# A change to a kernel

A Trainium2 kernel in raw Bass. Each change is traced through the code before it is run; then its result is given, and at the end why.

## The inputs

From the reference program:

~~~python
D_MODEL = 1024
BATCH = 1
SEQ = 256
DEPTH = 1
CHUNK = 64
HEAD_DIM = 64
N_HEADS_SB = 4
N_HEADS_CH = 8
CONV_CH = 256
CONV_WIDTH = 3
N_PREV_CHUNKS = 8
BAND = (N_PREV_CHUNKS + 1) * CHUNK
REL_CLIP = 128
Q_BLOCK = 128
D_SB = N_HEADS_SB * HEAD_DIM
D_CH = N_HEADS_CH * HEAD_DIM
D_MIX = D_SB + D_CH + CONV_CH
D_IN = 3 * D_SB + 3 * D_CH + 3 * CONV_CH
N_OUT_GROUPS = D_MIX // HEAD_DIM
D_FF = ((8 * D_MODEL // 3 + 255) // 256) * 256
EPS = 1e-6
GMLP_WIDTH = 768
GMLP_GROUPS = 4
GMLP_GROUP_DIM = GMLP_WIDTH // GMLP_GROUPS
GMLP_CHUNK = 128
HEADS_PER_GROUP = 4
DILATED_GROUPS = ((128, 1), (512, 4), (2048, 16))
N_ATTN_GROUPS = 3
N_ATTN_HEADS = N_ATTN_GROUPS * HEADS_PER_GROUP
ATTN_WIDTH = N_ATTN_HEADS * HEAD_DIM
ATTN_OUT_WIDTH = HEADS_PER_GROUP * HEAD_DIM
ATTN_BLOCK = 128
ROPE_THETA = 500000.0
ROT_DIM = HEAD_DIM // 4
N_BRANCHES = 2
IN_WIDTH = 2 * GMLP_WIDTH + 3 * ATTN_WIDTH + N_BRANCHES * D_MODEL
D_FF_2 = 2816
_drawn_inputs = setup_inputs
def setup_inputs(seed=0):
    out = dict(first_inputs(seed))
    for name, value in second_inputs(seed + 1).items():
        if name != "x":
            out[name + "_2"] = value
    return out
def setup_inputs(seed=0):
    import zlib
    import numpy as np
    out = dict(_drawn_inputs(seed))
    spreads = {}
    factors = {'q_norm_w': 4.219,
     'k_norm_w': 5.337,
     'out_norm_w': 3.388,
     'ffn_norm_w': 4.665,
     'mix_norm_g_2': 7.198,
     'gmlp_norm_g_2': 27.676,
     'ffn_norm_g_2': 16.537,
     'conv_b_2': 47.222,
     'final_norm_g_2': 8.111,
     'b_spatial_2': 3.419}
    for name, (base, spread) in spreads.items():
        noise = np.random.default_rng([zlib.crc32(name.encode()), seed]).standard_normal(out[name].shape)
        drawn = base * np.exp(spread * noise) if base else spread * noise
        out[name] = __import__('jax').numpy.asarray(drawn.astype(out[name].dtype))
    for name, factor in factors.items():
        out[name] = (out[name] * factor).astype(out[name].dtype)
    return out
~~~

## The kernel

This version passes the check below. Parts that the changes do not touch are left out, as marked.

~~~python
import concourse.bass as bass
from concourse import mybir
import numpy as np
F32 = mybir.dt.float32
F32R = mybir.dt.float32r
I32 = mybir.dt.int32
ALU = mybir.AluOpType
ACT = mybir.ActivationFunctionType
AX = mybir.AxisListType
D = 1024
FF = 2816
NF = FF // 128
KT = D // 128
EPS = 1e-6
# ... lines 15 to 18 left out
UNIT = 1024
XT = 264
# ... lines 21 to 26 left out
V_ON, V_QK, V_CW, V_GG, V_C2, V_CB, V_N = 0, 8, 10, 16, 22, 88, 110
# ... lines 28 to 57 left out
        units.append([(name, k, c0, 128) for k in range(KT)])
    def groups(name, cols):
        for c0, w in cols:
# ... lines 61 to 74 left out
    for c0 in CONV_COLS:
# ... lines 76 to 93 left out
class Queue:
    def __init__(self, sem):
        self.sem, self.count, self.ops, self.seen = sem, 0, [], {}
    def wait(self, *tokens):
        for sem, value in tokens:
            if self.seen.get(sem.name, 0) < value:
                self.seen[sem.name] = value
                self.ops.append((None, sem, value))
    def __call__(self, fn, *tokens, inc=True):
        self.wait(*tokens)
        self.ops.append([fn, inc])
        if inc:
            self.count += 1
            return (self.sem, self.count)
    def mark(self):
        if not self.ops[-1][1]:
            self.ops[-1][1] = True
            self.count += 1
        return (self.sem, self.count)
    def dma(self, sem, value, fn, *tokens):
        self.wait(*tokens)
        self.ops.append((fn, sem))
        return (sem, value)
    def play(self, eng):
        for op in self.ops:
            if op[0] is None:
                eng.wait_ge(op[1], op[2])
            elif op[1] is True:
                op[0](eng).then_inc(self.sem, 1)
# ... lines 123 to 126 left out
def two_block_program(nc, T, out):
    units = weight_units()
    NU = len(units)
    NR, NH, LA = 4, 7, 5
    def at(off, name, shape, dt=F32):
        return nc.alloc_sbuf_tensor_at(name, shape, dt, offset=off)
    class Arena:
        def __init__(self, lo, hi=229360):
# ... lines 135 to 144 left out
    M = Arena(16512)
    vec = M("vec", [128, V_N])
# ... lines 147 to 162 left out
    xb_h, xb_l = xb[:, :, 0, :], xb[:, :, 1, :]
# ... lines 164 to 172 left out
    pb = [nc.alloc_psum_tensor(f"bank{i}", [128, 512], F32) for i in range(8)]
    def semaphore(name):
        return nc.alloc_semaphore(f"s_{name}")
    sraw = [semaphore(f"raw{i}") for i in range(NR)]
    P, A, V, G = [Queue(semaphore(n)) for n in ("pe", "act", "dve", "pool")]
    S = Queue(None)
    def mm(o, l, r, start, stop, *w, inc=False):
        return P(lambda e: e.matmul(o, l, r, start=start, stop=stop), *w, inc=inc)
# ... lines 181 to 184 left out
    def tr(o, i):
        P(lambda e: e.transpose(o, i, ident[:, :]), id_tok, inc=False)
    def act(o, i, f, *w, **kw):
        return A(lambda e: e.activation(o, i, f, **kw), *w)
    def copy(o, i, *w, **kw):
        return act(o, i, ACT.Copy, *w, **kw)
    def vcopy(o, i, *w):
        return V(lambda e: e.tensor_copy(o, i), *w)
    def tt(q, o, a, b, op, *w):
        return q(lambda e: e.tensor_tensor(out=o, in0=a, in1=b, op=op), *w)
    def ts(q, o, a, s1, s2, op0, op1, *w):
        if op1 is None:
            return q(lambda e: e.tensor_scalar(o, a, s1, None, op0=op0), *w)
        return q(lambda e: e.tensor_scalar(o, a, s1, s2, op0=op0, op1=op1), *w)
    def stt(o, a, s, b, op0, op1, *w):
        return V(lambda e: e.scalar_tensor_tensor(out=o, in0=a, scalar=s, in1=b, op0=op0, op1=op1), *w)
    def rsum(o, i, *w):
        return V(lambda e: e.tensor_reduce(o, i, AX.X, ALU.add), *w)
    def reciprocal(o, i, *w):
        return V(lambda e: e.reciprocal(o, i), *w)
    def low(o, src, hi, *w):
        return tt(V, o, src, hi.bitcast(F32), ALU.subtract, *w)
    def low_gain(o, src, gain, hi, *w):
        return stt(o, src, gain, hi.bitcast(F32), ALU.mult, ALU.subtract, *w)
    def memset(o, v, *w):
        return G(lambda e: e.memset(o, v), *w)
    def select(o, pattern, op, fill, base, cm, *w):
        return G(lambda e: e.affine_select(out=o, in_=o, compare_op=op, fill=fill, base=base,
                                           pattern=pattern, channel_multiplier=cm), *w)
    def inv_sqrt(o, i, n, *w):
        return tt(G, o, i, half[:, 0:n], ALU.pow, half_tok, *w)
    def flat(ap):
        return ap.rearrange("p a b -> p (a b)")
    def by64(ap):
        return ap.rearrange("p (g d) -> p g d", d=64)
    def over64(ap):
        return ap.unsqueeze(2).broadcast_to([128, ap.shape[1], 64])
    weights = {"split": 0, "load": 0, "unit": 0, "hold": False}
# ... lines 223 to 234 left out
    def load_unit(u):
        c, o = u // 2, slice(u % 2 * UNIT, u % 2 * UNIT + UNIT)
        raw_tok[u] = S.dma(semaphore(f"unit{u}"), 16, lambda e: e.dma_start(raw[c][:, o], T["w"][c - 2][:, o]))
        weights["load"] = c + 1
    def split_half(u, i):
        o = slice(i * 512, i * 512 + 512)
        src = first[:, 2 * u + i, XT:XT + 512]
        h, l = whi[u][:, o], wlo[u][:, o]
        whi_tok[u, i] = copy(h, src, first_tok[2 * u + i])
        wlo_tok[u, i] = wlo_tok[u] = low(l, src, h, whi_tok[u, i])
        weights["split"] = u + 1
    def split_to(u):
        while weights["split"] <= min(u, NU - 1) and not weights["hold"]:
            n = weights["split"]
# ... lines 249 to 251 left out
            src = raw[c % NR][:, (n % 2) * UNIT:(n % 2 + 1) * UNIT]
            h, l = whi[n % NH][:, :], wlo[n % NH][:, :]
            used_before = [wfree[n - NH]] if n >= NH else []
            whi_tok[n] = copy(h, src, raw_tok[n], *used_before)
            wlo_tok[n] = low(l, src, h, whi_tok[n])
            weights["split"] += 1
# ... lines 258 to 263 left out
    def later(fn):
        pending.append(fn)
# ... lines 266 to 270 left out
    def unit(u):
        split_to(u + LA)
        run_pending()
        P.wait(wlo_tok[u])
        return whi[u % NH], wlo[u % NH]
    def release(u):
        wfree[u] = P.mark()
        return wfree[u]
    bank_free = {i: [] for i in range(8)}
    def token_unit(u, ts_, xh, xl, banks, ready):
        h, l = unit(u)
        w = units[u][0][3]
        for t in ts_:
            for i, (_, k, _, _) in enumerate(units[u]):
# ... lines 285 to 287 left out
    def feature_unit(u, bank, x, ready):
        h, l = unit(u)
        for k in range(KT):
            mm(pb[bank][:, :], h[:, k * 128:k * 128 + 128], flat(x[:, k, :, :]), k == 0, False,
               *(bank_free[bank] if k == 0 else []), *ready(k))
        for k in range(KT):
            mm(pb[bank][:, 0:256], l[:, k * 128:k * 128 + 128], x[:, k, 0, :], False, k == KT - 1)
        return release(u)
    def join(o, bank, p, *w):
        a = copy(o, pb[bank][:, 256:512], p, *w)
        v = tt(V, o, pb[bank][:, 0:256], o, ALU.add, a)
        bank_free[bank] = [v]
        return v
    acc_tok = {}
    def out_unit(u, ts_, lh, ll, first, last, *w, halves=(0, 1)):
        h, l = unit(u)
        for t in ts_:
            for hf in halves:
# ... lines 306 to 309 left out
                if last:
                    acc_tok[t, hf] = P.mark()
# ... lines 312 to 318 left out
    def add_norm(t, slot, name, to):
        sqs = []
        for hf in range(2):
            bank = 4 + 2 * t + hf
            c = slice(hf * 512, hf * 512 + 512)
            v = tt(V, xres[:, t, c], pb[bank][:, :], xres[:, t, c], ALU.add, acc_tok[t, hf], *norm_tok["x"])
            bank_free[bank] = [v]
            sqs.append(act(to[:, c], xres[:, t, c], ACT.Square, v, *norm_tok[f"xn{hf}"], scale=1.0 / 32,
                           accum_out=ss[:, 2 * t + hf:2 * t + hf + 1]))
        norm_tok["x"] = [sqs[1]]
        g = ts(G, mean[:, t:t + 1], ss[:, 2 * t:2 * t + 1], ss[:, 2 * t + 1:2 * t + 2], EPS, ALU.add, ALU.add, sqs[1])
        g = inv_sqrt(rstd[:, t:t + 1], mean[:, t:t + 1], 1, g)
        for hf in range(2):
            c = slice(hf * 512, hf * 512 + 512)
            norm_tok[t, hf] = stt(to[:, c], xres[:, t, c], rstd[:, t:t + 1], gains[slot][:, c], ALU.mult, ALU.mult,
                                  g, gain_tok[name])
    def norm_transposes(t, dh, dl):
        for hf in range(2):
            bank = 2 + hf
            P.wait(norm_tok[t, hf], *bank_free[bank])
            for i in range(4):
                c = hf * 512 + i * 128
                tr(pb[bank][:, i * 128:i * 128 + 128], xn[:, c:c + 128])
            p = P.mark()
            norm_tok[f"xn{hf}"] = [p]
            src = pb[bank][:, :].rearrange("p (k t) -> p k t", k=4)
            oh = dh[:, 4 * hf:4 * hf + 4, t * 128:t * 128 + 128]
            ol = dl[:, 4 * hf:4 * hf + 4, t * 128:t * 128 + 128]
            a = copy(oh, src, p, *norm_tok["dst"])
            v = low(ol, src, oh, a)
# ... lines 349 to 352 left out
    def held_out(held, slot, name, dst):
        n = len(held)
        for i, (u, lh, ll, w) in enumerate(held):
            weights["hold"] = i >= n - 2
            out_unit(u, (0,), lh, ll, False, i == n - 1, *w)
        if dst is None:
            return last_out(held, slot, name)
        add_norm(0, slot, name, xn)
        for i, (u, lh, ll, w) in enumerate(held):
            if i == n - 1 and dst is not None:
# ... lines 363 to 369 left out
    def last_out(held, slot, name):
        gain = gains[slot]
        def squares(t, n, c, *w):
            return act(junk[:, c], xres[:, t, c], ACT.Square, *w, scale=1.0 / 32, accum_out=ss[:, n:n + 1])
        v, sqs = [], []
        for hf in range(2):
            c = slice(hf * 512, hf * 512 + 512)
            v.append(tt(V, xres[:, 0, c], pb[4 + hf][:, :], xres[:, 0, c], ALU.add, acc_tok[0, hf], *norm_tok["x"]))
            sqs.append(squares(0, hf, c, v[hf]))
        for hf in range(2):
            c = slice(hf * 512, hf * 512 + 512)
            product = tt(V, xn[:, c], xres[:, 0, c], gain[:, c], ALU.mult, v[hf], gain_tok[name], *norm_tok[f"xn{hf}"])
        g = ts(G, mean[:, 0:1], ss[:, 0:1], ss[:, 1:2], EPS, ALU.add, ALU.add, *sqs)
        g = inv_sqrt(rstd[:, 0:1], mean[:, 0:1], 1, g)
        for hf in range(2):
            c = slice(hf * 512, hf * 512 + 512)
            norm_tok[0, hf] = copy(xn[:, c], xn[:, c], g, product, scale=rstd[:, 0:1])
        sqs, v = [], []
        for n, (bank, c0, c1) in enumerate(((6, 0, 512), (7, 512, 768), (0, 768, 1024))):
            c = slice(c0, c1)
            for i, (u, lh, ll, w) in enumerate(held):
                h, l = unit(u)
                mm3(pb[bank][:, 0:c1 - c0], lh[:, 128:256], ll[:, 128:256], h[:, c], l[:, c], n == 2 and i == 0,
                    i == HOLD - 1, *(bank_free[bank] if n == 2 else []), *w)
            added = slice(c0, D) if n == 1 else c
            v.append(tt(V, xres[:, 1, added], pb[bank][:, 0:added.stop - c0], xres[:, 1, added], ALU.add, P.mark(),
                        *norm_tok["x"]))
            if n < 2:
                sqs.append(squares(1, 2 + n, c, v[n]))
                tt(V, last[:, c], xres[:, 1, c], gain[:, c], ALU.mult, v[n])
            else:
                most = ts(G, ss[:, 5:6], ss[:, 2:3], ss[:, 3:4], EPS, ALU.add, ALU.add, *sqs)
                total = V(lambda e: e.tensor_tensor_reduce(
                    junk[:, c], xres[:, 1, c], xres[:, 1, c], 1.0 / D, ss[:, 5:6], ALU.mult, ALU.add, mean[:, 1:2]),
                    v[n], most)
                product = tt(V, last[:, c], xres[:, 1, c], gain[:, c], ALU.mult)
        g = inv_sqrt(rstd[:, 1:2], mean[:, 1:2], 1, total)
        norm_tok[1, 0] = ts(V, last[:, 0:LAST], last[:, 0:LAST], rstd[:, 1:2], None, ALU.mult, None, g, product)
        norm_tok[1, 1] = copy(last[:, LAST:D], last[:, LAST:D], g, product, scale=rstd[:, 1:2])
    ld = {n: semaphore(n) for n in ("vec", "x", "bias", "ws", "bb", "pos")}
    first_tok = [S.dma(semaphore(f"first{k}"), 16, lambda e, k=k: e.dma_start(first[:, k, :], T["first"][k]))
                 for k in range(KT)]
    vec_tok = S.dma(ld["vec"], 16, lambda e: e.dma_start(vec[:, :], T["vec"]))
    for u in range(4, 2 * NR):
        load_unit(u)
    load_to(NR + 1)
    half_tok = memset(half[:, :], -0.5)
    one_tok = memset(ones[:, :], 1.0)
# ... lines 418 to 423 stand in the diff
    qb = N("qb", [128, 2, 512])
# ... lines 425 to 430 stand in the diff
    ktb = N("ktb", [128, 4, 256])
    bias = N("bias", [128, 8, 256])
    sbmask = N("sbmask", [128, 3, 128])
    tri_r = N("tri_r", [128, 128], F32R)
    negs_r = N("negs_r", [128, 128], F32R)
    dgr = N("dgr", [128, 2, 128])
    rbc = N("rbc", [128, 256])
    r2bc = N("r2bc", [128, 256])
    wk_at = (N.lo + 511) // 512 * 512
# ... lines 440 to 449 stand in the diff
    den = N("den", [128, 16])
    rden = N("rden", [128, 16])
    cva = at(qb_at, "cva", [128, 2, 256])
    cvh = at(qb_at + 2048, "cvh", [128, 2, 256])
    cvy = at(kb_at, "cvy", [128, 2, 256])
    g = memset(tri[:, :], -1.0)
    g = select(tri[:, :], [[-1, 128]], ALU.is_gt, 0.0, 0, 1, g)
# ... lines 457 to 462 stand in the diff
    g = tt(G, qkg[:, :], vec[:, V_QK:V_QK + 1], vec[:, V_QK + 1:V_QK + 2], ALU.mult, vec_tok)
    qkg_tok = ts(G, qkg[:, :], qkg[:, :], 0.125, None, ALU.mult, None, g)
    P.wait(one_tok)
    for _ in range(WARM):
        mm(pb[6][:, 0:128], ones[:, :], ones[:, :], True, True)
    A(lambda e: e.preload_act_table_set("natural_log_exp_and_others"), inc=False)
    xtok, xhi_tok = {}, {}
    for k in range(KT):
        x, gn = first[:, k, 0:256], first[:, k, 256:257]
        xhi_tok[k] = copy(xa_h[:, k, :], x, first_tok[k], scale=gn)
        xtok[k] = low_gain(xa_l[:, k, :], x, gn, xa_h[:, k, :], xhi_tok[k])
        split_half(k // 2, k % 2)
    def first_group(w, banks):
        for k in range(KT):
            u, o = k // 2, slice(k % 2 * 512, k % 2 * 512 + 512)
            h, l = whi[u][:, o], wlo[u][:, o]
            parts = ((xa_h, h, (xhi_tok[k], whi_tok[u, k % 2])), (xa_l, h, (xtok[k],)), (xa_h, l, (wlo_tok[u, k % 2],)))
            for i, (x, m, toks) in enumerate(parts):
                for t in range(2):
                    mm(pb[banks[t]][:, :], x[:, k, t * 128:t * 128 + 128], m, k == 0 and i == 0, k == KT - 1 and i == 2, *toks)
            if k % 2 == 1:
                release(u)
                split_to(LA + 1)
    def square_sum(i):
        k = 4 * i
        a = act(xsq[:, k:k + 4, :], first[:, k:k + 4, 0:256], ACT.Square)
        v = tt(V, xsq[:, k:k + 2, :], xsq[:, k:k + 2, :], xsq[:, k + 2:k + 4, :], ALU.add, a)
        return tt(V, xsq[:, k, :], xsq[:, k, :], xsq[:, k + 1, :], ALU.add, v)
    sq_tok = []
    split_to(4)
    for i in range(2):
        sq_tok.append(square_sum(i))
    sq_tok.append(tt(V, xsq[:, 0, :], xsq[:, 0, :], xsq[:, 4, :], ALU.add, *sq_tok))
    split_to(LA + 1)
    def rms_1():
        P.wait(sq_tok[2], one_tok)
        for t in range(2):
            mm(pb[7][:, t:t + 1], xsq[:, 0, t * 128:t * 128 + 128], ones[:, 0:1], True, True)
        v = ts(V, mean[:, 0:2], pb[7][:, 0:2], 1.0 / D, EPS, ALU.mult, ALU.add, P.mark())
        bank_free[7] = [v]
        return inv_sqrt(rstd[:, 0:2], mean[:, 0:2], 2, v)
    sb = {}
    def sb_transposes():
        P.wait(*sb["qk"])
        for half_, bank in ((0, 4), (1, 5)):
            for b in range(2):
                for t in range(2):
                    c, i = b * 256 + t * 128, half_ * 256 + b * 128
                    tr(pb[bank][:, c:c + 128], qa[:, t, i:i + 128])
            p = P.mark()
            if half_ == 0:
                sb["qT"] = copy(flat(qta[:, :, :]), pb[bank][:, :], p, scale=0.125)
                bank_free[bank] = [sb["qT"]]
            else:
                sb["kT"] = vcopy(flat(kta[:, :, :]), pb[bank][:, :], p)
                bank_free[bank] = [sb["kT"]]
    def sb_scores(b):
        scored = []
        for i in range(2):
            q, k, bank = qta[64 * i:64 * i + 64, b, :], kta[64 * i:64 * i + 64, b, :], 4 + i
            mm(pb[bank][:, 0:256], k[:, 0:128], q, True, True, sb["qT"], sb["kT"], *bank_free[bank])
            scored.append(mm(pb[bank][:, 256:384], k[:, 128:256], q[:, 128:256], True, True, inc=True))
        for i in range(2):
            zm, sp, _, _ = wk[4 * i:4 * i + 4]
            v = tt(V, zm[:, :], pb[4 + i][:, 0:384], flat(sbmask[:, :, :]), ALU.add, scored[i], sbm_tok,
                   *sb.get(("out", 2 * b + i - 2), []))
            bank_free[4 + i] = [v]
            a = act(sp[:, :], zm[:, :], ACT.Abs, v)
            a = act(sp[:, :], sp[:, :], ACT.Exp, a, scale=-1.0)
            sb["sp", 2 * b + i] = act(sp[:, :], sp[:, :], ACT.Ln, a, bias=1.0)
        for i in range(2):
            zm, sp, L, gm = wk[4 * i:4 * i + 4]
            sb["L", 2 * b + i] = stt(L[:, :], zm[:, :], 0.0, sp[:, :], ALU.max, ALU.add, sb["sp", 2 * b + i])
            sb["g", 2 * b + i] = stt(gm[:, :], zm[:, :], 0.0, sp[:, :], ALU.min, ALU.subtract)
    def sb_parts(b):
        for i in range(2):
            h, L = 2 * b + i, wk[4 * i + 2]
            sb["Lh", h] = copy(L_h[i][:, :], L[:, :], sb["L", h], sb["g", h])
        for i in range(2):
            h, L = 2 * b + i, wk[4 * i + 2]
            sb["Ll", h] = low(L_l[i][:, :], L[:, :], L_h[i][:, :], sb["Lh", h])
    def sb_after(b):
        for i in range(2):
            h, gm, bank = 2 * b + i, wk[4 * i + 3], 4 + i
            o, hi, lo = pb[bank], L_h[i], L_l[i]
            mm(o[:, 0:384], tri_r[:, :], hi[:, :], True, False, sb["Lh", h], tri_tok, neg_tok, *bank_free[bank])
            mm(o[:, 128:256], negs_r[:, :], hi[:, 256:384], False, False)
            mm(o[:, 0:384], tri_r[:, :], lo[:, :], False, False, sb["Ll", h])
            p = mm(o[:, 128:256], negs_r[:, :], lo[:, 256:384], False, True, inc=True)
# ... lines 552 to 598 stand in the diff
        g = []
        def roots():
            for t in range(2):
                v = rsum(m[:, 8 * t:8 * t + 8], by64(sq[t][:, :]), a[t])
                sq_free[t] = [v]
            g.append(inv_sqrt(r, m, 16, ts(G, m, m, EPS, None, ALU.add, None, v)))
        def scaled():
            return [tt(V, by64(x[:, t, :]), by64(x[:, t, :]), over64(r[:, 8 * t:8 * t + 8]), ALU.mult, *g)
                    for t in range(2)]
        return roots, scaled
    def ch_transposes(src, dst, toks, what):
        P.wait(*toks)
        for hf in range(2):
            bank = 4 + hf
            P.wait(*bank_free[bank])
            for b in range(2):
                for t in range(2):
                    c, i = b * 256 + t * 128, (2 * hf + b) * 128
                    tr(pb[bank][:, c:c + 128], src[:, t, i:i + 128])
            p = P.mark()
            d = flat(dst[:, 2 * hf:2 * hf + 2, :])
            if what == "qT":
                ch[what, hf] = copy(d, pb[bank][:, :], p, qkg_tok, scale=qkg[:, 0:1])
            else:
                ch[what, hf] = vcopy(d, pb[bank][:, :], p)
            bank_free[bank] = [ch[what, hf]]
    def ch_score(h):
        b, p0, bank, s = h // 2, 64 * (h % 2), 4 + h % 2, wk[h % 4]
        used_before = ch["T", h - 4] if h >= 4 else sb["out", 2] + sb["out", 3]
        q, k = qtb[p0:p0 + 64, b, :], ktb[p0:p0 + 64, b, :]
        mm(pb[bank][:, 0:256], q[:, 128:256], k, True, True, ch["qT", b // 2], ch["kT", b // 2], *bank_free[bank])
        p = mm(pb[bank][:, 256:384], q[:, 0:128], k[:, 0:128], True, True, inc=True)
        for c0, c1, m0, t in ((0, 256, 0, 1), (256, 384, 128, 0)):
            i = (h // 4) * 8 + t * 4 + h % 4
            v = V(lambda e, c0=c0, c1=c1, m0=m0, i=i: e.tensor_tensor_reduce(
                s[:, c0:c1], pb[bank][:, c0:c1], bias[:, h, m0:256], -1.0, BIG, ALU.add, ALU.min,
                nmx[:, i:i + 1]), p, bias_tok, *used_before)
# ... lines 636 to 660 stand in the diff
        v = tt(V, cvh[:, ft, :], cvh[:, ft, :], r2bc[:, :], ALU.mult, v, cv["r2bc"])
        w = [vec[:, V_CW + ft * 3 + j:V_CW + ft * 3 + j + 1] for j in range(3)]
        v = ts(V, cvy[:, ft, :], cvh[:, ft, :], w[2], None, ALU.mult, None, v)
        v = stt(cvy[:, ft, 1:256], cvh[:, ft, 0:255], w[1], cvy[:, ft, 1:256], ALU.mult, ALU.add, v)
        v = stt(cvy[:, ft, 2:256], cvh[:, ft, 0:254], w[0], cvy[:, ft, 2:256], ALU.mult, ALU.add, v)
        cv["y", ft] = tt(V, cvy[:, ft, :], cvy[:, ft, :], rbc[:, :], ALU.mult, v)
    def conv_unit(n):
        bank, ft = n % 2, n // 2 if n < 4 else n - 4
        p = feature_unit(next_units(1)[0], bank, xa, lambda k: [])
        if n in (0, 2):
            join(cva[:, ft, :], bank, p)
        elif n in (1, 3):
            v = join(cvh[:, ft, :], bank, p)
            cv["h", ft] = v
        else:
            v = join(cvh[:, ft, :], bank, p, cv["y", ft])
            cv["out"] = tt(V, cvy[:, ft, :], cvh[:, ft, :], cvy[:, ft, :], ALU.mult, v)
    def rstd_rows():
        for t in range(2):
            v = ts(V, dgr[:, t, :], ident[:, :], rstd[:, t:t + 1], -1.0, ALU.mult, ALU.mult, id_tok, *rstd_tok)
        parts = []
        def split():
            parts.append(copy(dgr_h[:, :], flat(dgr[:, :, :]), v))
            parts.append(low(dgr_l[:, :], flat(dgr[:, :, :]), dgr_h[:, :], parts[0]))
        later(split)
        def rows():
            P.wait(*parts, neg_tok, *bank_free[7])
            mm(pb[7][:, 0:256], negs_r[:, :], dgr_h[:, :], True, False)
            mm(pb[7][:, 0:256], negs_r[:, :], dgr_l[:, :], False, True)
            a = copy(rbc[:, :], pb[7][:, 0:256], P.mark())
            bank_free[7] = [a]
            cv["r2bc"] = act(r2bc[:, :], rbc[:, :], ACT.Square, a)
        return rows
    def group_1(i, dst):
        w = GROUPS_1[i][1]
        banks = (2 * (i % 2), 2 * (i % 2) + 1)
        for u in next_units(w // 128):
# ... lines 698 to 704 left out
            if i == 1 and not rstd_tok:
                rstd_tok.append(rms_1())
                sb["qk"] = [ts(V, qa[:, t, :], qa[:, t, :], rstd[:, t:t + 1], None, ALU.mult, None, group_tok[0][t],
                               *rstd_tok) for t in range(2)]
            if u == weights["unit"] - 1:
                toks = []
                for t in range(2):
                    scaled = {"scale": rstd[:, t:t + 1]} if i else {}
                    a = copy(dst[:, t, 0:w], pb[banks[t]][:, 0:w], p, *rstd_tok, **scaled)
                    bank_free[banks[t]] = [a]
                    toks.append(a)
                group_tok[i] = toks
            yield
    group_tok = {}
    rstd_tok = []
    for _ in group_1(0, qa):
        pass
    for _ in group_1(1, va):
        pass
    sb["v"] = group_tok[1]
    spread = rstd_rows()
    bias_ld = S.dma(ld["bias"], 16, lambda e: e.dma_start(bias[:, :, :], T["bias"]))
    bias_tok = memset(bias[0:64, :, 192:256], -BIG, bias_ld)
    for n, _ in enumerate(group_1(2, qb)):
        if n == 0:
            sb_transposes()
        elif n == 1:
            sb_scores(0)
            later(lambda: sb_parts(0))
    q_roots, q_scaled = head_norm(qb, group_tok[2], 0)
    q_roots()
    for n, _ in enumerate(group_1(3, kb)):
        if n == 0:
            spread()
# ... lines 739 to 745 stand in the diff
            qn = q_scaled()
    k_roots, k_scaled = head_norm(kb, group_tok[3], 1)
    for n, _ in enumerate(group_1(4, vb)):
        if n == 0:
# ... lines 750 to 830 stand in the diff
        arena = Arena(phase)
        hh = [arena(f"hh{name}{i}", [128, 256], F32R) for i in range(6)]
        hl = [arena(f"hl{name}{i}", [128, 256], F32R) for i in range(6)]
        hx = [arena(f"hx{name}{i}", [128, 256]) for i in range(2)]
        ga = [arena(f"ga{name}{i}", [128, 256]) for i in range(2)]
        ux = [arena(f"ux{name}{i}", [128, 512]) for i in range(2)]
        uf = arena(f"uf{name}", [128, 4, 256])
        gr = [arena(f"gr{name}{i}", [128, 256]) for i in range(2)] if activation is conv_gelu else ga
        plan = [(what, f, next_units({"up": 4, "gu": 2, "g": 1, "dn": 1}[what])) for what, f in ffn_steps()]
        done, htok, utok, g_tok, x_tok, finish_gate = {}, {}, [], {}, {}, {}
        def gate(f, p):
            v = join(gr[f % 2][:, :], gate_bank(f), p)
            later(lambda: gate_after(f, v))
        def gate_after(f, v):
            g_tok[f], finish_gate[f] = activation(f, ga[f % 2], gr[f % 2], v)
            if f < 4:
                later(lambda: product(f, uf[:, f, :], *utok))
        def up(f, p):
            g = finish_gate[f]()
            v = join(hx[f % 2][:, :], gate_bank(f) + 1, p, htok[f - 2])
            x_tok[f] = tt(V, hx[f % 2][:, :], hx[f % 2][:, :], ga[f % 2][:, :], ALU.mult, v, g)
            later(lambda: split_product(f))
        def product(f, u, *w):
            g = finish_gate[f]()
            x_tok[f] = tt(V, hx[f % 2][:, :], u, ga[f % 2][:, :], ALU.mult, g, *w)
            split_product(f)
        def split_product(f):
            x, h, l = hx[f % 2][:, :], hh[f % 6][:, :], hl[f % 6][:, :]
            a = copy(h, x, x_tok[f], *([done[f - 6]] if f >= 6 else []))
            htok[f] = low(l, x, h, a)
# ... lines 861 to 863 left out
        def down(f):
            return hh[f % 6], hl[f % 6], [htok[f]]
        def ready(k, t=1):
            return [norm_tok["T", t, k // 4]]
        def up_transposes():
            for i in range(2):
                P.wait(*xtoks, *bank_free[i])
                for f in range(2):
                    for t in range(2):
                        c = f * 256 + t * 128
                        tr(pb[i][:, c:c + 128], ux[t][:, (2 * i + f) * 128:(2 * i + f) * 128 + 128])
                utok.append(copy(flat(uf[:, 2 * i:2 * i + 2, :]), pb[i][:, :], P.mark()))
                bank_free[i] = [utok[i]]
        us, xtoks = plan[0][2], []
        for t in range(2):
            for n, u in enumerate(us):
# ... lines 880 to 884 left out
            xtoks.append(copy(ux[t][:, :], pb[t][:, :], P.mark()))
# ... lines 886 to 905 left out
    def conv_gelu(f, g, raw_g, v):
        w = [vec[:, V_C2 + 3 * f + j:V_C2 + 3 * f + j + 1] for j in range(3)]
        a = act(g[:, :], raw_g[:, :], ACT.Identity, v, scale=w[2], bias=vec[:, V_CB + f:V_CB + f + 1])
        v = stt(g[:, 1:256], raw_g[:, 0:255], w[1], g[:, 1:256], ALU.mult, ALU.add, a)
        v = stt(g[:, 2:256], raw_g[:, 0:254], w[0], g[:, 2:256], ALU.mult, ALU.add, v)
# ... lines 911 to 922 left out
    G.wait(*after_mix)
    ws_tok = select(ws[:, :, :], [[0, 4], [1, 128]], ALU.is_ge, 0.0, 0, -1, ws_ld)
    g = G(lambda e: e.iota(dist_i[:, :], [[-1, 256]], base=128, channel_multiplier=1))
    g = G(lambda e: e.tensor_copy(dist[:, :], dist_i[:, :]), g)
    memset(dmask[:, 0, :], 0.0)
    for i, step in ((1, 4.0), (2, 16.0)):
        r = ts(G, rnd[:, :], dist[:, :], 1.0 / step, MAGIC, ALU.mult, ALU.add, g)
        r = ts(G, rnd[:, :], rnd[:, :], MAGIC, step, ALU.subtract, ALU.mult, r)
        r = tt(G, rnd[:, :], rnd[:, :], dist[:, :], ALU.subtract, r)
        r = ts(G, rnd[:, :], rnd[:, :], 0.0, -BIG, ALU.is_equal, ALU.mult, r)
        g = ts(G, dmask[:, i, :], rnd[:, :], BIG, None, ALU.add, None, r)
# ... lines 934 to 938 left out
    def step(o, a, s1, s2, op0, op1=None, *w):
        return ts(G, o, a, s1, s2, op0, op1, *w, (G.sem, G.count))
    def plus(o, a, b, op=ALU.add):
        return tt(G, o, a, b, op, (G.sem, G.count))
    def nearest(o, a, scale):
        step(o, a, scale, MAGIC, ALU.mult, ALU.add)
# ... lines 945 to 948 left out
    G(lambda e: e.tensor_copy(posf, pos_i[:, :]), pos_tok)
# ... lines 950 to 958 left out
    parts = ((m1, 8), (h0, 16), (h1, 24))
    step(big, m1, 0.0, None, ALU.mult)
    step(small, m1, 0.0, None, ALU.mult)
    for b, v in parts:
        hi, lo = split_angle(v)
        take(big, big, b, -hi)
        take(small, small, b, -lo)
# ... lines 966 to 980 left out
    ang_tok = [step(c_, c_, TWO_PI / 4, None, ALU.add)]
    def sines(f):
        if f == 12:
            a = act(rope[:, :, 0, :].rearrange("p t i -> p i t"), ang[:, 1, :].rearrange("p (i t) -> p i t", t=2),
                    ACT.Sin, *ang_tok)
            rope_tok.append(a)
            a = act(rope[:, :, 1, :].rearrange("p t i -> p i t"), ang[:, 0, :].rearrange("p (i t) -> p i t", t=2),
                    ACT.Sin)
            rope_tok.append(a)
    rope_tok = []
    ffn(xa, silu, 1, "mix_norm_g_2", (xb_h, xb_l), sines)
    load_gain(1, "final_norm_g_2", norm_tok[1, 0], norm_tok[1, 1])
    qtok = at(xa_at, "qtok", [128, 2, 768])
    ktok = at(xa_at + 6144, "ktok", [128, 2, 768])
    N = Arena(C.lo)
    qt = N("qt", [128, 6, 256])
    kt = N("kt", [128, 6, 256])
    sc = [N(f"sc{i}", [128, 768]) for i in range(2)]
    pt = [N(f"pt{i}", [128, 768]) for i in range(2)]
    K = Arena(C.lo)
# ... lines 1001 to 1005 left out
    N.lo = max(N.lo, K.lo)
# ... lines 1007 to 1018 left out
    def group_2(i, dst, c0, func=ACT.Copy):
# ... lines 1020 to 1022 left out
        if i == 0:
            for n, u in enumerate(us):
                if n == 3:
                    norm_transposes(1, xb_h, xb_l)
                token_unit(u, (0,), xb_h, xb_l, banks, ready_x)
        for u in us:
            token_unit(u, (1,) if i == 0 else (0, 1), xb_h, xb_l, banks, ready_x)
            p = release(u)
            if u == us[-1]:
                done[i] = []
                for t in range(2):
                    a = act(dst[:, t, c0:c0 + w], pb[banks[t]][:, 0:w], func, p)
                    bank_free[banks[t]] = [a]
                    done[i].append(a)
            yield
    rotated = []
    def rotate(x, toks, h0=0, h1=12):
        n, r = h1 - h0, list(rotated)
        for t in range(2):
            x3 = by64(x[:, t, :])[:, h0:h1, :]
# ... lines 1043 to 1045 left out
            for j, (a, b) in enumerate(((x1, cos), (x2, sin), (x1, sin), (x2, cos))):
                g = tt(G, m[j], a, b, ALU.mult, *toks, *rope_tok, *r)
            tt(G, x1, m[0], m[1], ALU.subtract, g)
            g = tt(G, x2, m[2], m[3], ALU.add)
# ... lines 1050 to 1052 left out
    def qk_transposes(src, dst, b, bank, toks, scale):
        P.wait(*toks, *bank_free[bank])
        for i in range(2):
            for t in range(2):
                tr(pb[bank][:, i * 256 + t * 128:i * 256 + t * 128 + 128], src[:, t, (b + i) * 128:(b + i) * 128 + 128])
# ... lines 1058 to 1062 left out
        bank_free[bank] = [r]
# ... lines 1064 to 1066 left out
    def dl_scores(m):
# ... lines 1068 to 1076 left out
        for i in range(2):
            s, b0, b1, n = sc[i], 4 + 2 * i, 5 + 2 * i, 2 * m + i
            m0, m1 = dmin[:, 2 * n:2 * n + 1], dmin[:, 2 * n + 1:2 * n + 2]
            den, inv = dden[:, n:n + 1], drec[:, n:n + 1]
# ... lines 1081 to 1094 left out
        for i in range(2):
            a, den, inv = dl["e", m, i]
            v = reciprocal(inv, den, a)
            dl["p", m, i] = ts(V, sc[i][:, 0:3 * w], sc[i][:, 0:3 * w], inv, None, ALU.mult, None, v)
    def dl_probs(m):
        t = STEPS[m][1]
        nb = 6 if t else 3
        for i in range(2):
            P.wait(dl["p", m, i])
            for bank, b0, b1 in ((4 + 2 * i, 0, min(nb, 4)), (5 + 2 * i, 4, nb)):
                if b0 >= b1:
                    continue
                P.wait(*bank_free[bank])
# ... lines 1108 to 1127 left out
    def dl_finish():
        o, src = xa_h[:, 6:8, :], pb[3][:, :].rearrange("p (k t) -> p k t", k=2)
        a = copy(o, src, *dl["out", 3])
        branch_tok.append(low(xa_l[:, 6:8, :], src, o, a))
        bank_free[3] = [branch_tok[-1]]
# ... lines 1133 to 1142 left out
    def token_mix(i, toks):
        bank = 4 + i
        P.wait(ws_tok, *toks, *bank_free[bank])
# ... lines 1146 to 1156 left out
    def token_gelu(i):
        pair = flat(uT[:, 2 * i:2 * i + 2, :])
        gelu_tok[i] = act(pair, pair, ACT.Gelu, u_tok[i])
    def token_read(i):
        bank, y = 4 + i, yy[i]
# ... lines 1162 to 1166 left out
        bank_free[bank] = [v]
# ... lines 1168 to 1171 left out
    def token_split(i):
        o, src = xa_h[:, 2 * i:2 * i + 2, :], yy[i][:, :].rearrange("p (k t) -> p k t", k=2)
# ... lines 1174 to 1179 left out
    for i, (dst, c0) in enumerate(((qtok, 0), (qtok, 512))):
# ... lines 1181 to 1229 left out
        later(lambda i=i: token_read(i))
    for i in range(2):
        later(lambda i=i: token_product(i))
# ... lines 1233 to 1247 left out
    def merge(d):
        u = next_units(1)[0]
        h, l = unit(u)
        P.wait(*branch_tok)
# ... lines 1252 to 1282 left out
    for t in range(2):
        for hf in range(2):
            c = slice(hf * 512, hf * 512 + 512) if t == 0 else (slice(0, LAST), slice(LAST, D))[hf]
            s = semaphore(f"out{t}{hf}")
            src = (xn if t == 0 else last)[:, c]
            ends.append((A if t == 1 and hf == 1 else S).dma(
                s, 16, lambda e, src=src, t=t, c=c: e.dma_start(out[:, t, c], src), norm_tok[t, hf]))
    S.wait(*ends)
# ... lines 1291 to 1308 left out
def host_layout(I):
# ... lines 1310 to 1315 left out
        for name, k, c0, n in pieces:
# ... lines 1317 to 1329 left out
    vec = np.concatenate([tiles(I["out_norm_w"][0]), qk, taps1,
# ... lines 1331 to 1359 left out
~~~

## The check

Each version is built for the chip and then run in the instruction-level simulator with its race detector on. The run must end, and the outputs must be finite and agree with the reference within bounds. A version can fail by a data race, a semaphore race, a deadlock, NaN or inf, wrong values, a read of memory that it has not written, or a refusal by the build. The simulator fills memory that was never written with NaN and refuses most reads of bytes that still belong to an earlier tile. The race detector takes semaphore waits and drains, with what follows from them, as order. Queue order serves between TensorE's matmuls and transposes, except in the row-tile case below; on another engine it does not order a compute instruction's write after an earlier compute instruction's read, whatever the distance. It also counts as data races, when nothing orders them, two engines on one PSUM bank and 32-partition quadrant, reads included; two matmuls from different row tiles of one tiling mode into one bank and quadrant; and two Pool instructions in which different Q7 cores both read or both write the same 16 partitions, the cores being counted from each operand's start partition. A wait on an engine's compute instruction covers its earlier compute instructions. Most reads of SBUF or PSUM bytes last written under another tensor's name are refused, padding included.

## Change 1, to the kernel above

~~~diff
--- before.py
+++ after.py
@@ -418,6 +418,7 @@
     g = memset(ident[:, :], 0.0)
     id_tok = select(ident[:, :], [[-1, 128]], ALU.not_equal, 1.0, 0, 1, g)
     N = Arena(phase)
+    qa_at = N.lo
     qa = N("qa", [128, 2, 512])
     va = N("va", [128, 2, 256])
     qb_at = N.lo
@@ -425,6 +426,7 @@
     kb_at = N.lo
     kb = N("kb", [128, 2, 512])
     vb = N("vb", [128, 2, 512])
+    qta_at = N.lo
     qta = N("qta", [128, 2, 256])
     kta = N("kta", [128, 2, 256])
     qtb = N("qtb", [128, 4, 256])
@@ -440,10 +442,13 @@
     tri, negs = [at(wk_at + 512 * i, n, [128, 128]) for i, n in enumerate(("tri", "negs"))]
     wk = [N(f"wk{i}", [128, 384]) for i in range(8)]
     L_h, L_l = [[at(wk_at + (4 * i + j) * 1536, f"L{j}{i}", [128, 384], F32R) for i in range(2)] for j in range(2)]
+    blk = at(wk_at + 1024, "blk", [128, 128])
     dgr_h, dgr_l = [at(N.lo + 1024 * i, f"dgr{p}", [128, 256], F32R) for i, p in enumerate("hl")]
     yt = [N(f"yt{i}", [128, 512]) for i in range(2)]
     sq = [N(f"sq{i}", [128, 512]) for i in range(2)]
-    st = N("st", [128, 4, 16])
+    blk_r = N("blk_r", [128, 128], F32R)
+    eps = N("eps", [128, 1])
+    parts_sq = [[at(o + 2048 * j, f"sq{p}{o}", [128, 512], F32R) for j, p in enumerate("hl")] for o in (qa_at, qta_at)]
     hst = N("hst", [128, 2, 2, 16])
     qkg = N("qkg", [128, 1])
     nmx = N("nmx", [128, 16])
@@ -457,6 +462,11 @@
     tri_tok = G(lambda e: e.tensor_copy(tri_r[:, :], tri[:, :]), g)
     g = memset(negs[:, :], -1.0)
     neg_tok = G(lambda e: e.tensor_copy(negs_r[:, :], negs[:, :]), g)
+    memset(blk[:, :], 0.0)
+    memset(blk[0:64, 0:64], 1.0, (G.sem, G.count))
+    g = memset(blk[64:128, 64:128], 1.0)
+    blk_tok = G(lambda e: e.tensor_copy(blk_r[:, :], blk[:, :]), g)
+    eps_tok = memset(eps[:, :], EPS)
     g = memset(sbmask[:, :, :], 0.0)
     select(sbmask[:, 0, :], [[1, 128]], ALU.is_gt, -BIG, 0, -1, g)
     sbm_tok = select(sbmask[:, 2, :], [[1, 128]], ALU.is_gt, -BIG, 0, -1)
@@ -552,47 +562,49 @@
             v = tt(V, gm[:, :], o[:, 0:384], gm[:, :], ALU.add, p, sb["g", h])
             bank_free[bank] = [v]
             sb["w", h] = act(gm[:, :], gm[:, :], ACT.Exp, v)
-    def sb_out(h):
-        gm = wk[4 * (h % 2) + 3]
-        c = slice(h * 64, h * 64 + 64)
-        o0, o1 = pb[7][:, h * 64:h * 64 + 64], pb[7][:, 256 + h * 64:256 + h * 64 + 64]
-        mm(o0, gm[:, 0:128], va[:, 0, c], True, True, sb["w", h], *sb["v"], *bank_free[7])
-        mm(o1, gm[:, 128:256], va[:, 0, c], True, False)
-        sb["out", h] = [mm(o1, gm[:, 256:384], va[:, 1, c], False, True, inc=True)]
+    def sb_out(b):
+        for k in range(2):
+            for i in range(2):
+                h, gm = 2 * b + i, wk[4 * i + 3]
+                o = pb[7][64 * i:64 * i + 64, 256 * b + 128 * k:256 * b + 256]
+                mm(o, va[:, k, h * 64:h * 64 + 64], gm[:, 256 * k:256 + 128 * k], k == 0, k == 1,
+                   sb["w", h], *sb["v"], *bank_free[7])
+        sb["out", 2 * b] = sb["out", 2 * b + 1] = [P.mark()]
     finishes = [0]
-    sq_free, ytok = {0: [], 1: []}, {}
-    def finish(bank, kt, ptok, den_col=None, den_tok=None):
+    set_free, ytok = {0: [], 1: []}, {}
+    def finish(y, ybank, kt, ytoks, sbank):
         n = finishes[0]
         finishes[0] += 1
-        y, s2, m8, r8 = yt[n % 2], sq[n % 2], st[:, n, 0:8], st[:, n, 8:16]
-        src, stok = pb[bank][:, :], ptok
-        if den_tok is not None:
-            stok = tt(V, by64(y[:, :]), by64(src), over64(rden[:, den_col:den_col + 8]), ALU.mult, ptok, den_tok)
-            src = y[:, :]
-        g, v = [], []
-        def roots():
-            a = act(s2[:, :], src, ACT.Square, stok, *sq_free[n % 2], scale=0.125)
-            sums = rsum(m8, by64(s2[:, :]), a)
-            sq_free[n % 2] = [sums]
-            g.append(inv_sqrt(r8, m8, 8, ts(G, m8, m8, EPS, None, ALU.add, None, sums)))
+        f, (h, l), z = sq[n % 2], parts_sq[n % 2], yt[n % 2]
+        parts, summed = [], []
+        def squares():
+            a = act(f[:, :], y, ACT.Square, *ytoks, *set_free[n % 2], scale=0.125)
+            parts.append(copy(h[:, :], f[:, :], a))
+            parts.append(low(l[:, :], f[:, :], h[:, :], parts[0]))
+        def sums():
+            P.wait(*parts, blk_tok, *bank_free[sbank])
+            mm(pb[sbank][:, :], blk_r[:, :], h[:, :], True, False)
+            mm(pb[sbank][:, :], blk_r[:, :], l[:, :], False, True)
+            summed.append(P.mark())
         def scaled():
-            v.append(tt(V, by64(y[:, :]), by64(src), over64(r8), ALU.mult, *g, stok))
-        def transposed():
-            P.wait(*v)
+            a = act(f[:, :], pb[sbank][:, :], ACT.Ln, *summed, eps_tok, bias=eps[:, 0:1])
+            bank_free[sbank] = [a]
+            a = act(f[:, :], f[:, :], ACT.Exp, a, scale=-0.5)
+            v = []
             for b in range(2):
-                for t in range(2):
-                    c, i = b * 256 + t * 128, t * 256 + b * 128
-                    tr(pb[bank][:, c:c + 128], y[:, i:i + 128])
-            p = P.mark()
-            gn = [vec[:, V_ON + kt + b:V_ON + kt + b + 1] for b in range(2)]
-            for b in range(2):
-                a = copy(xb_h[:, kt + b, :], pb[bank][:, b * 256:b * 256 + 256], p, scale=gn[b])
-            for b in range(2):
-                ytok[kt + b] = low_gain(xb_l[:, kt + b, :], pb[bank][:, b * 256:b * 256 + 256], gn[b],
-                                        xb_h[:, kt + b, :], a)
-            bank_free[bank] = [ytok[kt + 1]]
-        return roots, scaled, transposed
-    ch = {}
+                c = slice(b * 256, b * 256 + 256)
+                v.append(stt(z[:, c], y[:, c], vec[:, V_ON + kt + b:V_ON + kt + b + 1], f[:, c], ALU.mult, ALU.mult,
+                             a, *ytoks))
+            if ybank is not None:
+                bank_free[ybank] = v
+            return v
+        def split(v):
+            src, o = z[:, :].rearrange("p (k t) -> p k t", k=2), xb_h[:, kt:kt + 2, :]
+            a = copy(o, src, *v)
+            ytok[kt] = ytok[kt + 1] = low(xb_l[:, kt:kt + 2, :], src, o, a)
+            set_free[n % 2] = [a, ytok[kt]]
+        return squares, sums, scaled, split
+    ch, sq_free = {}, {0: [], 1: []}
     def head_norm(x, toks, n):
         m, r = hst[:, n, 0, :], hst[:, n, 1, :]
         a = [act(sq[t][:, :], x[:, t, :], ACT.Square, toks[t], *sq_free[t], scale=0.125) for t in range(2)]
@@ -636,25 +648,40 @@
             ch["e", h] = act(s[:, c0:c1], s[:, c0:c1], ACT.Exp, v, bias=nmx[:, i:i + 1], scale=-1.0,
                              accum_out=den[:, i:i + 1])
         bank_free[bank] = [v]
+    def ch_scores(h):
+        ch_score(h)
+        ch_score(h + 1)
+        later(lambda: ch_norm(h))
+    def ch_norm(h):
+        g, r = h // 4, h % 4
+        pair = [x[:, :].rearrange("p (g t h) -> p g t h", g=2, t=2)[:, g, :, r:r + 2] for x in (rden, den)]
+        v = reciprocal(*pair, ch["e", h], ch["e", h + 1])
+        for i in range(2):
+            s = wk[r + i]
+            for c, t in ((slice(0, 256), 1), (slice(256, 384), 0)):
+                one = rden[:, g * 8 + t * 4 + r + i:g * 8 + t * 4 + r + i + 1]
+                ch["e", h + i] = ts(V, s[:, c], s[:, c], one, None, ALU.mult, None, v)
     def ch_probs(h):
+        ch_prob(h)
+        ch_prob(h + 1)
+    def ch_prob(h):
         bank, s, pt = 6 + h % 2, wk[h % 4], wk[4 + h % 4]
         used_before = ch["out", h - 4] if h >= 4 else sb["out", 2] + sb["out", 3]
         P.wait(ch["e", h], *bank_free[bank])
-        for i in range(3):
-            tr(pb[bank][:, i * 128:i * 128 + 128], s[:, i * 128:i * 128 + 128])
+        for c, i in enumerate((2, 0, 1)):
+            tr(pb[bank][:, c * 128:c * 128 + 128], s[:, i * 128:i * 128 + 128])
         p = P.mark()
         ch["T", h] = [p]
         ch["pT", h] = copy(pt[:, :], pb[bank][:, 0:384], p, *used_before)
         bank_free[bank] = [ch["pT", h]]
     def ch_out(h):
-        bank, pt, c, o = 2 + h // 4, wk[4 + h % 4], slice(h * 64, h * 64 + 64), (h % 4) * 64
-        o0, o1 = pb[bank][:, o:o + 64], pb[bank][:, 256 + o:256 + o + 64]
-        mm(o1, pt[:, 0:128], vb[:, 0, c], True, False, ch["pT", h], *ch["v"], *bank_free[bank])
-        mm(o1, pt[:, 128:256], vb[:, 1, c], False, True)
-        ch["out", h] = [mm(o0, pt[:, 256:384], vb[:, 0, c], True, True, inc=True)]
-    def ch_finish(g):
-        v = V(lambda e: e.reciprocal(rden[:, g * 8:g * 8 + 8], den[:, g * 8:g * 8 + 8]), ch["e", 4 * g + 3])
-        return finish(2 + g, 2 + 2 * g, ch["out", 4 * g + 3][0], 8 * g, v)
+        bank, c0 = 2 + h // 4, 256 * (h // 2 % 2)
+        for k in range(2):
+            for i in range(2):
+                v, pt = vb[:, k, (h + i) * 64:(h + i) * 64 + 64], wk[4 + (h + i) % 4]
+                mm(pb[bank][64 * i:64 * i + 64, c0 + 128 * k:c0 + 256], v, pt[:, 256 * k:256 + 128 * k], k == 0, k == 1,
+                   ch["pT", h + i], *ch["v"], *bank_free[bank])
+        ch["out", h] = ch["out", h + 1] = [P.mark()]
     cv = {}
     def conv_taps(ft):
         v = tt(V, cvh[:, ft, :], cvh[:, ft, :], cva[:, ft, :], ALU.mult, cv["h", ft])
@@ -739,7 +766,6 @@
             sb_after(0)
         elif n == 1:
             sb_out(0)
-            sb_out(1)
             sb_scores(1)
             later(lambda: sb_parts(1))
         elif n == 2:
@@ -750,81 +776,61 @@
             sb_after(1)
             k_roots()
         elif n == 1:
-            sb_out(2)
-            sb_out(3)
-            sb_roots, sb_scaled, sb_finish = finish(7, 0, sb["out", 3][0])
-            sb_roots()
+            sb_out(1)
+            sb_squares, sb_sums, sb_scaled, sb_split = finish(pb[7][:, :], 7, 0, sb["out", 3], 6)
+            sb_squares()
             ch_transposes(qb, qtb, qn, "qT")
         elif n == 2:
             kn = k_scaled()
         else:
-            sb_scaled()
+            sb_sums()
             ch_transposes(kb, ktb, kn, "kT")
+    later(lambda: later(lambda v=sb_scaled(): sb_split(v)))
     ch["v"] = group_tok[4]
     norm_tok["x"] = [S.dma(ld["x"], 16, lambda e: e.dma_start(xres[:, :, :], T["x"]), *rstd_tok)]
     load_gain(0, "ffn_norm_w")
     load_gain(1, "mix_norm_g_2")
     conv_unit(0)
-    sb_finish()
-    ch_score(0)
-    ch_score(1)
+    ch_scores(0)
     conv_unit(1)
-    ch_probs(0)
-    ch_probs(1)
-    ch_score(2)
-    ch_score(3)
+    ch_scores(2)
     conv_taps(0)
     conv_unit(2)
+    ch_probs(0)
+    ch_scores(4)
+    conv_unit(3)
     ch_out(0)
-    ch_out(1)
     ch_probs(2)
-    ch_probs(3)
-    ch_score(4)
-    ch_score(5)
-    conv_unit(3)
-    ch_out(2)
-    ch_out(3)
-    ch_roots, ch_scaled_0, ch_finish_0 = ch_finish(0)
-    later(ch_roots)
-    ch_probs(4)
-    ch_probs(5)
-    ch_score(6)
-    ch_score(7)
+    ch_scores(6)
     conv_taps(1)
     conv_unit(4)
+    ch_out(2)
+    squares_0, sums_0, scaled_0, split_0 = finish(pb[2][:, :], 2, 2, ch["out", 2], 0)
+    squares_0()
+    ch_probs(4)
+    conv_unit(5)
     ch_out(4)
-    ch_out(5)
     ch_probs(6)
-    ch_probs(7)
-    conv_unit(5)
-    ch_scaled_0()
-    ch_out(6)
-    ch_out(7)
-    ch_roots, ch_scaled_1, ch_finish_1 = ch_finish(1)
-    later(ch_roots)
+    sums_0()
+    later(lambda: split_0(scaled_0()))
     us = next_units(KT)
     def mix_1(k):
         return us[k], xb_h[:, k, :], xb_l[:, k, :], [ytok[k]]
+    cv_squares, cv_sums, cv_scaled, cv_split = finish(flat(cvy[:, :, :]), None, 6, [cv["out"]], 1)
+    later(cv_squares)
     for k in range(KT - HOLD):
         u, lh, ll, w = mix_1(k)
         out_unit(u, (0, 1), lh, ll, k == 0, False, *w)
         release(u)
         if k == 0:
-            ch_finish_0()
-            P.wait(cv["out"], *bank_free[1])
-            for t in range(2):
-                for ft in range(2):
-                    c = t * 256 + ft * 128
-                    tr(pb[1][:, c:c + 128], cvy[:, ft, t * 128:t * 128 + 128])
-            cv_roots, cv_scaled, cv_finish = finish(1, 6, P.mark())
-            later(cv_roots)
+            ch_out(6)
+            squares_1, sums_1, scaled_1, split_1 = finish(pb[3][:, :], 3, 4, ch["out", 6], 0)
+            squares_1()
         elif k == 1:
-            ch_scaled_1()
-        elif k == 2:
-            ch_finish_1()
-            cv_scaled()
-        elif k == 3:
-            cv_finish()
+            sums_1()
+            cv_sums()
+            later(lambda: later(lambda v=scaled_1(): split_1(v)))
+            later(lambda: later(lambda v=cv_scaled(): cv_split(v)))
     held_out([mix_1(k) for k in range(KT - HOLD, KT)], 0, "ffn_norm_w", (xa_h, xa_l))
     def ffn(x, activation, slot, name, dst, between=lambda f: None):
         xh, xl = x[:, :, 0, :], x[:, :, 1, :]
~~~

### Trace

1. The diff, hunk by hunk.
 - Hunks 1 and 2 name `qa_at` and `qta_at`.
 - Hunk 3 adds `blk` at `wk_at + 1024`, `blk_r`, `eps`, and `parts_sq` over `qa` (4096 bytes) and over `qta`/`kta` (2048 + 2048). It drops `st`.
 - Hunk 4 adds four Pool memsets and one Pool copy.
 - Hunk 5 rewrites `sb_out` (bank 7, transposed output) and `finish` (`sq`, `yt`, `parts_sq`, a sum bank). It also splits the `sq_free` bookkeeping into `set_free` and `sq_free`.
 - Hunk 6 adds `ch_scores` and `ch_norm`, and rewrites `ch_prob` and `ch_out` (banks 2, 3, 6, 7).
 - Hunks 7 and 8 reorder the calls.

2. `blk` on Pool. `memset(blk[:, :], 0.0)` is followed by `memset(blk[0:64, 0:64], 1.0, (G.sem, G.count))`, which waits for it. The third memset starts at partition 64, so its core 0 writes partitions 64-79, which core 4 wrote in the first. The wait on the first memset stands in the same queue ahead of it. The Trainium skill's GPSIMD page asks for such a wait where a Pool instruction reads partitions that a different core wrote; for two writes, as here, the rule is the check's. The `blk_r` copy waits on the third memset. `blk` takes bytes 1024 to 1535 of `wk[0]`. The first later writer there is the `zm` add, which waits on `sbm_tok`, a later Pool token. Closed.

3. `sb_out(b)` shapes. For k=0, output `pb[7][64i:64i+64, 256b:256b+256]` takes `gm[:, 0:256]`. For k=1, columns 256b+128 to 256b+256 take `gm[:, 256:384]`. Widths are 256 and 128 on both sides, and `lhsT` is `va[:, k, 64 columns]`. The two heads lie on partitions 0-63 and 64-127, hence different quadrants, so each start flag clears only its own bits. Pair b=1 starts after b=0 has finished, and clearing bits keeps data. Values and legality hold.

4. Does `parts_sq[0]` overwrite a live `qa`? `qa` is last read by `sb_transposes` on P. The square in `squares()` waits on `sb["out", 3]`, a later P token, which covers those transposes. `copy(h)` follows on A, and `low(l)` waits on `parts[0]`. `parts_sq[1]` lies on `qta`/`kta`, last read by `sb_scores(1)`; its first writer waits on `ch["out", 2]`, later on P. Both close.

5. Removed waits in `finish`. The old line was `a = act(s2[:, :], src, ACT.Square, stok, *sq_free[n % 2], scale=0.125)`, with `sq_free` shared with `head_norm`. The new line is `a = act(f[:, :], y, ACT.Square, *ytoks, *set_free[n % 2], scale=0.125)`, with `set_free` starting as `{0: [], 1: []}` and filled only by `split`. `head_norm` still writes `sq[t]` and still stores its reader in `sq_free[t] = [v]`. Question: what orders the first `finish` after `head_norm`'s reads of `sq[0]`?

6. The order of calls in group 4.
 - Before the loop, `head_norm(kb, group_tok[3], 1)` queues Squares into `sq[0]` and `sq[1]` on A.
 - At n=0, `sb_after(1)` queues two V adds into `gm` and two A Exps. Then `k_roots()` queues `rsum(..., by64(sq[0]), a[0])` and the `sq[1]` one on V.
 - At n=1, `sb_out(1)` runs, then `finish` with n=0, so `f = sq[0]`, then `sb_squares()`.
 - The A Square therefore writes `sq[0]`. Its waits are `sb["out", 3]` and an empty `set_free[0]`.

7. Does the P token imply the `rsum`? The P matmuls of `sb_out(1)` wait on `sb["w", 2]`, `sb["w", 3]`, `sb["v"]` and `bank_free[7]`. `sb["w", h]` is an A Exp that waits on its V add. Both V adds precede the `rsum`s in V's queue, so their counts say nothing of the later reads. `sb["v"]` comes from A copies of group 1, and `bank_free[7]` from the A copy into `rbc`. None covers `rsum`.

8. Do weight tokens between n=0 and n=1 cover it? For unit u, `split_to(u + LA)` queues A copies that wait on `raw_tok[n]` and `wfree[n - NH]`. With n = u+5 and NH = 7, that is `wfree[u - 2]`, an earlier P mark. `P.wait(wlo_tok[u])` names a V low queued about five units earlier, before the `rsum`. The refill code for `raw` is partly left out; a refill reuses slots of already split units, whose V readers are older too. `sb_parts(1)`, pending from group 3, waits on V tokens made before `head_norm(kb, ...)`.

9. Could A's own order help? The A queue holds the old Square, then the new one; between them V must read. V may still be reading `sq[0]` when A's new Square starts, and nothing makes A wait on V at or past the `rsum`. The Trainium skill's overview says the engines run in parallel and synchronize only through semaphores. This is an unordered write after read on `sq[0]`, across ScalarE and VectorE.

10. The other three `finish` calls. n=1 uses `sq[1]` after `ch["out", 2]`, reached through `ch_norm` on V, which follows `k_roots`; ordered. n=2 (cv) and n=3 read `set_free` when their squares run, after `sb_split` and `split_0` have filled it: `later(split_0...)` is queued ahead of `later(cv_squares)`, and `squares_1()` comes after unit k=0. Ordered.

11. Banks. Sum banks are 6, 0, 1, 0 in turn. Banks 6 and 7 return through `bank_free` when `sb_scaled` runs inside `conv_unit(0)`, before `ch_probs(0)`. Sum bank 0 for n=3 waits on `scaled_0`'s Ln. No conflict is seen there.

12. Deferred splits. `ytok[2]` exists after unit k=0, and `ytok[4..7]` after the unit at k=3, whose existence the old `elif k == 3` branch supports. The body of `run_pending` and the value of `HOLD` are left out; no fault rests on them.

13. Weighing. The finding that stands is the lost `sq_free` wait: `sb_squares` writes `sq[0]` while `k_roots`' `rsum` of `sq[0]` is ordered by nothing printed. The missing order exists on every schedule, so the race detector is expected to report it. Build legality and space show no fault (`st` frees 256 bytes; `blk_r` and `eps` take 516 before padding). The forecast is a data race.

Verdict before the run: it fails with a data race (chance of passing: 8 in 100).

### Result

The version failed with a data race.

~~~text
RaceCondition: Single-core race (core 0)
WRITE(sq0_122) without proper synchronization with prior op READ(sq0_122) which is DVE instruction #69, but this WRITE is only synchronized with DVE instructions through #68.
Prior Instruction I-5804 : DVE TensorReduce out=[dt.float32@hst_130_set+32:[[64, 128], [1, 8]]] in=[dt.float32@sq0_122_set:[[512, 128], [64, 8], [1, 64]]] op=AluOpType.add axis=AxisListType.X  update:S[s_dve]++1
Current Instruction I-4602 : ACT Activation wait:S[s_pe]>=30 out=[dt.float32@sq0_122_set:[[512, 128], [1, 512]]] in=[dt.float32@bank7_set:[[512, 128], [1, 512]], 0, 0.125, 0] func=ActivationFunctionType.Square  update:S[s_act]++1
~~~

## Trying a fix

Step 13, resting on steps 5 to 8: DVE TensorReduce #69 is the `rsum` of `sq[0]` in `k_roots`. The ACT Square I-4602, from `sb_squares`, waits only for `s_pe>=30`, which gives order through DVE #68. The repair supplies `sq_free`.

~~~diff
--- before.py
+++ after.py
@@ -579,5 +579,5 @@
         parts, summed = [], []
         def squares():
-            a = act(f[:, :], y, ACT.Square, *ytoks, *set_free[n % 2], scale=0.125)
+            a = act(f[:, :], y, ACT.Square, *ytoks, *set_free[n % 2], *sq_free[n % 2], scale=0.125)
             parts.append(copy(h[:, :], f[:, :], a))
             parts.append(low(l[:, :], f[:, :], h[:, :], parts[0]))
~~~

`k_roots` stores its reductions in `sq_free` before `sb_squares` is called, so the Square now waits for the read of `sq[0]`; the second `finish` gets the same cover for `sq[1]`. The added wait names DVE work already queued, which does not depend on this Square, so no cycle arises. No bytes or counts change. The remaining risk is a second fault hidden behind the first, in the deferred splits or the reused banks. Chance of passing: 83 in 100.

The patched version passed the check.

The run confirms that the one added wait cures the reported race in this check; the patched version was not run on a chip. It keeps the whole change and gives up only the unsafe overlap of the first Square with the reduce. For the later `finish` calls the wait is a guard, since step 10 finds them ordered already. Passing `*sq_free[0]` with `sb["out", 3]` in the first call would also do.

## Why change 1 failed

`head_norm` and `finish` share `sq`, so a write of it must be ordered after the last read of the old contents. The rule comes from the kernel's own sharing and from the Trainium skill's overview, by which engines synchronize only through semaphores. Before the change, one dictionary, `sq_free`, carried both users' reader tokens. A chip is exposed too: the reduce could sum squares of the wrong tensor and spoil the key norm.

The trace in hindsight. The forecast was right. Step 5 decided it by listing the wait that left with the old `finish`. Steps 6 to 9 then showed that nothing printed orders the write, and the message bears out step 7: the order falls one VectorE instruction short.

Recounted and correct: sum banks 6, 0, 1, 0; `wfree[u - 2]` from u+5 and 7; 256 bytes freed against 516 taken.

Steps 8, 10, 11 and 12 lean partly on the left-out body of `run_pending`, and step 8 also on the left-out refill code. The pass of the patched version settles the doubts on banks, `blk` and deferred splits for that check only. The trace named no second fault, and the run showed none.

To carry over. When a rewrite gives one user of a shared scratch buffer its own table of free tokens, list every other reader of that buffer and check that the next writer is still ordered after each of those reads, by that reader's token or by a wait that covers it. A wait chain through other engines may stop just before that read.
